# A change to a kernel

A Trainium2 kernel in raw Bass. Each change is traced through the code before it is run; then its result is given, and at the end why.

## The inputs

From the reference program:

~~~python
D_MODEL = 1024
BATCH = 1
SEQ = 256
DEPTH = 2
CHUNK = 64
N_MIXERS = 2
N_SB_LAYERS = (DEPTH + 1) // 2
N_RG_LAYERS = DEPTH // 2
SB_HEADS = 16
SB_HEAD_DIM = D_MODEL // SB_HEADS
Q_BLOCK = 128
RG_WIDTH = D_MODEL
RG_BLOCKS = 16
RG_BLOCK_DIM = RG_WIDTH // RG_BLOCKS
RG_CONV = 4
RG_C = 8.0
D_FF = 4 * D_MODEL
EPS = 1e-6
DEPTH_2 = 1
N_META = 16
CONV_CH = 512
CONV_KERNEL = 31
RWKV_WIDTH = 512
RWKV_HEAD = 64
RWKV_HEADS = RWKV_WIDTH // RWKV_HEAD
RANK_W = 64
RANK_A = 64
RANK_G = 128
N_BRANCH = 2
SHIFT_TOTAL = 3 * RWKV_WIDTH + RANK_W + RANK_A + RANK_G
IN_SPLITS = [CONV_CH, 2 * CONV_CH, 2 * CONV_CH + SHIFT_TOTAL]
IN_TOTAL = 2 * CONV_CH + SHIFT_TOTAL + N_BRANCH * D_MODEL
RWKV_SPLITS = [RWKV_WIDTH, 2 * RWKV_WIDTH, 3 * RWKV_WIDTH, 3 * RWKV_WIDTH + RANK_W, 3 * RWKV_WIDTH + RANK_W + RANK_A]
PEER_HEADS = 8
PEER_NKEYS = 128
PEER_EXPERTS = PEER_NKEYS * PEER_NKEYS
PEER_DHALF = 128
PEER_TOPK = 16
TOK_BLOCK = 256
RMS_EPS = 1e-6
LN_EPS = 1e-5
GN_EPS = 64e-5
def setup_inputs(seed=0):
    out = dict(first_inputs(seed))
    for name, value in second_inputs(seed + 1).items():
        if name != "x":
            out[name + "_2"] = value
    return out
def setup_inputs(seed=0):
    import zlib
    import numpy as np
    out = dict(_drawn_inputs(seed))
    spreads = {}
    factors = {'rg_conv_b': 2.675,
     'rg_b_a': 53.542,
     'rg_b_x': 25.585,
     'g_mix_2': 3.629,
     'conv_b_2': 28.884,
     'conv_ln_g_2': 40.568,
     'conv_ln_b_2': 43.136,
     'w_up_2': 6.665,
     'k_k_2': 18.789,
     'k_a_2': 3.194,
     'gn_g_2': 49.368,
     'gn_b_2': 47.184,
     'g_ffn_2': 25.792,
     'g_final_2': 31.603}
    for name, (base, spread) in spreads.items():
        noise = np.random.default_rng([zlib.crc32(name.encode()), seed]).standard_normal(out[name].shape)
        drawn = base * np.exp(spread * noise) if base else spread * noise
        out[name] = __import__('jax').numpy.asarray(drawn.astype(out[name].dtype))
    for name, factor in factors.items():
        out[name] = (out[name] * factor).astype(out[name].dtype)
    return out
~~~

## The kernel

This version passes the check below. Parts that the changes do not touch are left out, as marked.

~~~python
import math
import concourse.bass as bass
from concourse import mybir
from contextlib import ExitStack
F32 = mybir.dt.float32
F32R = mybir.dt.float32r
U32 = mybir.dt.uint32
ALU = mybir.AluOpType
ACT = mybir.ActivationFunctionType
AX = mybir.AxisListType
P = 128
D = 1024
KT = D // P
SEQ = 256
META = 16
# ... lines 16 to 18 left out
HD = 64
# ... lines 20 to 23 left out
RH = RW // HD
CH = 64
# ... lines 26 to 29 left out
PH = 8
NK = 128
TOPK = 16
SEL = PH * TOPK
EPS, LN_EPS, GN_EPS = 1e-6, 1e-5, 64e-5
DECAY = -math.exp(-0.5)
LEVELS = 6
# ... lines 37 to 44 stand in the diff
N_ROW_DMAS = 27
class Plan:
    def __init__(self):
        self.n, self.at, self.uses = 0, {}, [0] * BANKS
    def add(self, name, bank=None):
        b = self.n % BANKS if bank is None else bank
        self.n += 1
        self.at[name] = (self.n, b, self.uses[b])
        self.uses[b] += 1
    def loop(self, name, rounds, banks, more=0):
        self.at[name] = (self.n, list(banks), [self.uses[b] for b in banks])
# ... lines 56 to 58 left out
def make_plan():
    plan = Plan()
# ... lines 61 to 69 left out
        for tt in range(2):
# ... lines 71 to 108 left out
    for tt in range(3):
        for s in range(3):
            plan.add(f"nat{s}_{tt}")
    for tt in range(3):
# ... lines 113 to 116 left out
        for tt in range(3):
            plan.add(f"Y{lv}_{tt}")
        for tt in range(3):
# ... lines 120 to 122 left out
    for tt in range(3):
# ... lines 124 to 152 left out
    for m in range(5):
        for j in range(4 * m, min(4 * m + 4, 2 * PH)):
            plan.add(f"pq{j}")
        if m:
            plan.add(f"sc0_{m - 1}")
    by_act = [plan.at[f"pq{j}"][1] for j in range(2 * PH - 4, 2 * PH)]
    for tt in range(2):
        for j, name in enumerate(("xn", "hn")):
            for m in range(2):
                plan.add(f"{name}{tt}_{m}", by_act[2 * j + m])
# ... lines 163 to 168 stand in the diff
                      ("up1", 16), ("down1", 16), ("w_rwkv", 7), ("w_conv", 4), ("w_gate", 8),
                      ("rwkv_out", 2), ("conv_out", 2), ("wo2", 4), ("keys", 1), ("w_q", 8)):
    SLOTS[_name] = _at
    _at += _count
# ... lines 173 to 176 left out
UNITS_OF = []
# ... lines 178 to 208 left out
    for n, (s, _, _) in enumerate(UNITS_OF):
        rel[s] = (True, n + 1)
    return rel
def build(nc, x, norm_mix, norm_mlp, mlp_w1, mlp_w2, sb_w_qkv, sb_w_o, rg_w_in, rg_conv_w,
# ... lines 213 to 217 left out
    with ctx:
        def sb(name, shape, dt=F32):
            return ctx.enter_context(nc.sbuf_tensor(name, shape, dt))
        def sem(name):
            return ctx.enter_context(nc.semaphore(name))
        plan = make_plan()
        release = make_release(plan)
        used_at = make_used_at(plan)
        bank = [ctx.enter_context(nc.psum_tensor(f"bank{b}", [P, 512], F32)) for b in range(BANKS)]
# ... lines 227 to 234 left out
        ident = sb("ident", [P, P])
# ... lines 236 to 255 left out
        def overlay(*tensors):
            made, at = [], 0
            with ExitStack() as stack:
                for t in tensors:
                    if isinstance(t, int):
                        stack.enter_context(nc.sbuf_tensor(f"gap{at}_{t}", [P, t - at], F32))
                        at = t
                        continue
                    name, *shape = t
                    made.append([stack.enter_context(nc.sbuf_tensor(f"{name}_{part}", [P, *shape], F32R))
# ... lines 266 to 268 left out
        (w_a, m_hl), _ = overlay(("w_a", UNITS, KT * P), 10240, ("m", KT, SEQ))
        (u_hl,), SPLIT_END = overlay(2 * UNITS * KT * P, ("u", FF // P, SEQ))
        (y_hl, w_d, w_c), _ = overlay(("y", 2 * RT, SEQ), SPLIT_D, ("w_d", UNITS, KT * P), SPLIT_C,
                                      ("w_c", UNITS, KT * P))
        ARENA = 27942
        arena = sb("arena", [P, ARENA])
        def area(at, *shape):
            size = math.prod(shape)
            assert at + size <= ARENA, (at, shape)
            flat = arena[:, at:at + size]
            if len(shape) == 1:
                return flat
            if len(shape) == 2:
                return flat.rearrange("p (a b) -> p a b", b=shape[1])
            return flat.rearrange("p (a b c) -> p a b c", b=shape[1], c=shape[2])
# ... lines 284 to 303 left out
        Nm, NT, X, XT, Y, MT = (area(10296 + 1536 * j, 3, RH, CH) for j in range(6))
# ... lines 305 to 309 left out
        mix, mt2, ct = area(17464, KT, SEQ), area(19512, SEQ), area(19768, RT, SEQ)
        osq, orr = area(25894, RT, SEQ), area(26918, RT, SEQ)
        keyT, pq = area(0, 2 * PH, NK), area(2048, 2 * PH, SEQ)
        hnat, fnat = area(6840, 2, D), area(8888, 2, D)
# ... lines 314 to 338 stand in the diff
            if j < 12:
                return g_arena[:, j - 8, :]
            t = (sq if j < 14 else xT)[:].rearrange("p k n -> p (k n)")
            return t[:, (j % 2) * D:(j % 2 + 1) * D]
        consts_built, pool_chain, act_chain, dve_chain = map(sem, (
            "consts_built", "pool_chain", "act_chain", "dve_chain"))
        x_loaded, rows_loaded, bd_loaded, updown_loaded, gfin_loaded = map(sem, (
            "x_loaded", "rows_loaded", "bd_loaded", "updown_loaded", "gfin_loaded"))
        w_loaded = [sem(f"w_loaded{j}") for j in range(RING)]
        group_done = sem("group_done")
        bank_free = [sem(f"bank_free{b}") for b in range(BANKS)]
        x_ready, sq_ready, mean_ready, rs_ready, h_ready = map(sem, (
            "x_ready", "sq_ready", "mean_ready", "rs_ready", "h_ready"))
        lnz_ready, sp_ready, cum_done, w_ready, o_done, u_step = map(sem, (
            "lnz_ready", "sp_ready", "cum_done", "w_ready", "o_done", "u_step"))
        h_whole, h_high, w_high, w_split, gate_high, y_high, y_split, mix_high = map(sem, (
            "h_whole", "h_high", "w_high", "w_split", "gate_high", "y_high", "y_split", "mix_high"))
        mix_split = sem("mix_split")
        lam_ready, xc_ready, ri_ready, at_ready, m_ready, mroot_ready, y_ready = map(sem, (
            "lam_ready", "xc_ready", "ri_ready", "at_ready", "m_ready", "mroot_ready", "y_ready"))
        zf_ready, kks_ready, lw_ready, kkn_ready, ksq_ready, lp_ready, p_ready, rk_ready, kb_ready = map(sem, (
            "zf_ready", "kks_ready", "lw_ready", "kkn_ready", "ksq_ready", "lp_ready", "p_ready",
            "rk_ready", "kb_ready"))
        mt_ready, yc_ready, st_ready, owk_ready, osq_ready = map(sem, (
            "mt_ready", "yc_ready", "st_ready", "owk_ready", "osq_ready"))
        cy_ready, csq_ready, cin_ready, cin_sig, yb_in, mix_ready = map(sem, (
            "cy_ready", "csq_ready", "cin_ready", "cin_sig", "yb_in", "mix_ready"))
# ... lines 366 to 374 stand in the diff
            return slice(0, TOK) if j == 5 else slice(META, TOK)
        real = slice(META, TOK)
        block = ctx.enter_context(nc.Block())
        def wait_group(eng, name):
            n, b, _ = plan.at[name]
            eng.wait_ge(group_done, n)
            return bank[b]
        def free(name):
            return bank_free[plan.at[name][1]]
        def wait_out(eng, *names):
            for name in names:
                _, b, used = plan.at[name]
                eng.wait_ge(bank_free[b], used + 1)
        def raw_unit(n):
            s, half, kind = UNITS_OF[n]
            w = wring[:, s % RING, :].rearrange("p (k n) -> p k n", n=512 if kind == "wide" else 256)
            if kind == "rows":
                return w[:, 4 * half:4 * half + 4, :]
# ... lines 393 to 398 left out
        def _(sp_):
            def load(s, src, kt, cols):
                if s >= RING:
                    is_split, n = release[s - RING]
                    sp_.wait_ge(w_split if is_split else group_done, n)
                dst = wring[:, s % RING, 0:kt * cols].rearrange("p (k n) -> p k n", n=cols)
                sp_.dma_start(dst, src).then_inc(w_loaded[s % RING], 16)
# ... lines 406 to 431 left out
            for j in range(8):
                c0 = (D if j < 4 else 0) + 256 * (j % 4)
# ... lines 434 to 451 left out
        def _(pool):
            chain = [0]
            def link(ins):
                chain[0] += 1
                ins.then_inc(pool_chain, 1)
                pool.wait_ge(pool_chain, chain[0])
# ... lines 458 to 490 left out
            hs = head_sum[:].rearrange("p (b j) -> p b j", j=HD)
# ... lines 492 to 526 left out
            g.iota(io16[:], [[1, TOPK]], base=0, channel_multiplier=0,
# ... lines 528 to 533 left out
            for s_, w in ((0, rg_w_a), (1, rg_w_x)):
                wv = w[0].rearrange("(k two) i j -> two i k j", two=2)
                for half in range(2):
                    pool.dma_start(bd[half * HD:(half + 1) * HD, s_, :, half * HD:(half + 1) * HD],
                                   wv[half]).then_inc(bd_loaded, 16)
# ... lines 539 to 567 stand in the diff
            a = nc.scalar
            def link(ins):
                chain[0] += 1
                ins.then_inc(act_chain, 1)
                act.wait_ge(act_chain, chain[0])
            def row(t, at, v, r):
                act.dma_start(rows[at:at + r, t, :], v.rearrange("(r p) -> r p", p=P)).then_inc(rows_loaded, 16)
            for v, src in enumerate((norm_mix[0], norm_mix[1], norm_mlp[0], norm_mlp[1], norm_final)):
                row(0, v * KT, src, KT)
            for v in range(CONV):
                row(0, (5 + v) * KT, rg_conv_w[0, v], KT)
            for v, src in enumerate((rg_conv_b[0], rg_b_a[0], rg_b_x[0], rg_lambda[0], g_mix[0], g_ffn[0])):
                row(0, (9 + v) * KT, src, KT)
            act.dma_start(rows[0:CK * RT, 1, :],
                          conv_w[0].rearrange("t (r p) -> (t r) p", p=P)).then_inc(rows_loaded, 16)
            for v, src in enumerate((conv_b[0], conv_ln_g[0], conv_ln_b[0], w0[0], a0[0], k_k[0], k_a[0],
# ... lines 584 to 587 left out
            def split_high(count=1):
                for n in range(split[0], split[0] + count):
                    s = UNITS_OF[n][0]
                    act.wait_ge(w_loaded[s % RING], 16 * (s // RING + 1))
                    if n >= UNITS and n not in (range(UNIT["w_gate"], UNIT["w_gate"] + UNITS)):
                        act.wait_ge(group_done, used_at[n - UNITS])
                    a.activation(unit(n, 0), raw_unit(n), ACT.Copy).then_inc(w_high, 1)
                split[0] += count
            def split_mlp(layer):
                n0 = UNIT[f"up{layer}"]
                with act.Fori(0, MLP_UNITS // 8 - 1, 1) as i:
                    for n in range(n0 + UNITS, n0 + UNITS + 8):
                        s = UNITS_OF[n][0]
                        act.wait_ge(w_loaded[s % RING], i * 16 + 16 * (s // RING + 1))
                        act.wait_ge(group_done, i * 8 + used_at[n - UNITS])
# ... lines 603 to 726 left out
            for tt in range(3):
                n = CH if tt == 0 else P
                for s_ in range(3):
                    pb = wait_group(act, f"nat{s_}_{tt}")
                    a.activation(nat[s_][0:n, tt, :], pb[0:n, :], ACT.Copy,
                                 scale=-1.0 if s_ == 2 else 1.0).then_inc(free(f"nat{s_}_{tt}"), 1)
# ... lines 733 to 738 left out
            for tt in range(3):
                n = CH if tt == 0 else P
                pb = wait_group(act, f"GV_{tt}")
                a.activation(G1[0:n, tt].rearrange("p h s -> p (h s)"), pb[0:n, :], ACT.Copy).then_inc(free(f"GV_{tt}"), 1)
            for c in range(NCH):
                p0 = CH * ((c - 1) % 2) if c else 0
                if c:
                    pb = wait_group(act, f"OA_{c}")
                    a.activation(owk[:, :, (c - 1) * CH:c * CH],
                                      pb[:, 0:RT * CH].rearrange("p (q t) -> p q t", t=CH), ACT.Copy).then_inc(free(f"OA_{c}"), 1)
                pb = wait_group(act, f"U_{c}")
                a.activation(Uc[p0:p0 + CH].rearrange("p h v -> p (h v)"), pb[p0:p0 + CH, :], ACT.Copy).then_inc(free(f"U_{c}"), 1)
# ... lines 751 to 761 left out
            a.activation(y_hl[0][:, 0:RT, :], owk, ACT.Copy).then_inc(y_high, 1)
# ... lines 763 to 768 left out
            a.activation(y_hl[0][:, RT:2 * RT, :], cy, ACT.Copy).then_inc(y_high, 1)
            gates(KT + KT // 2, KT // 2)
            split_high(UNITS)
            for m in range(KT):
                if m % 2:
                    split_high()
                act.wait_ge(mix_ready, m + 1)
                a.activation(h_hl[0][:, m, real], mix[:, m, :], ACT.Copy).then_inc(mix_high, 1)
# ... lines 777 to 812 stand in the diff
            chain = [0]
            v = nc.vector
            def link(ins):
                chain[0] += 1
                ins.then_inc(dve_chain, 1)
                dve.wait_ge(dve_chain, chain[0])
            def mark(ins):
                chain[0] += 1
                ins.then_inc(dve_chain, 1)
            def settle():
                dve.wait_ge(dve_chain, chain[0])
# ... lines 824 to 827 left out
            def norm(j, gain=None, dst=hT):
# ... lines 829 to 838 left out
                for kt in range(KT):
                    ins = v.scalar_tensor_tensor(dst[:, kt, c], xT[:, kt, c], pc(gain, kt), rs[:, 0:n],
                                                 ALU.mult, ALU.mult)
                    ins.then_inc(h_whole if dst is hT else x_ready, 1)
# ... lines 843 to 1161 left out
            def split_branch(i):
                part = slice(RT * i, RT * (i + 1))
                dve.wait_ge(y_high, i + 1)
                v.tensor_tensor(y_hl[1][:, part, :], (owk, cy)[i], y_hl[0][:, part, :].bitcast(F32),
                                ALU.subtract).then_inc(y_split, 1)
# ... lines 1167 to 1192 left out
            for m in range(KT):
                dve.wait_ge(mix_high, m + 1)
                v.tensor_tensor(h_hl[1][:, m, real], mix[:, m, :], h_hl[0][:, m, real].bitcast(F32),
                                ALU.subtract).then_inc(mix_split, 1)
            residual([f"wo2{m}" for m in range(KT)])
            norm(6, 14)
            for m in range(4):
# ... lines 1200 to 1206 stand in the diff
                for r_ in range(src.shape[1]):
# ... lines 1208 to 1334 stand in the diff
            def open_bank(name):
                _, b, used = plan.at[name]
                if used:
                    pe.wait_ge(bank_free[b], used)
                return bank[b]
            def transposed(dst, src, n):
                return nc.tensor.transpose(dst, src, ident[0:n, 0:n])
            pe.wait_ge(consts_built, 1)
            pe.wait_ge(x_loaded, 32)
            for kt in range(KT):
                pb = open_bank(f"xT{kt}")
                cols = slice(kt * P, (kt + 1) * P)
                transposed(pb[:, 0:META], metanat[0:META, cols], META)
                for tt in range(2):
                    last = transposed(pb[:, META + tt * P:META + (tt + 1) * P], xnat[:, tt, cols], P)
                last.then_inc(group_done, 1)
# ... lines 1351 to 1354 left out
            transposed(pb[:, 256:256 + 10 * RT + ZT], rows[0:10 * RT + ZT, 2, :],
                       10 * RT + ZT).then_inc(group_done, 1)
            def norm(j):
                c = norm_cols(j)
                pb = open_bank(f"ms{j}")
                for kt in range(KT):
                    pe.wait_ge(sq_ready, KT * j + kt + 1)
                    last = mm(pb[:, 0:c.stop - c.start], mean_d[:], sq[:, kt, c], start=kt == 0, stop=kt == KT - 1)
                last.then_inc(group_done, 1)
# ... lines 1364 to 1373 left out
            def project(names, phase, moving, ready=None, first=0):
                for g_, name in enumerate(names):
# ... lines 1376 to 1380 left out
                    for kt in range(kts):
# ... lines 1382 to 1384 left out
                        last = products(pb[:, 0:r[0].shape[-1]],
# ... lines 1386 to 1399 left out
            for j in range(4):
                banks = [open_bank(f"v{j}_{tt}") for tt in range(2)]
                for half in range(2):
                    w = split_unit(UNIT["qkv"] + 2 * KT + 2 * j + half)
                    for tt in range(2):
                        for k in range(4):
                            kt = 4 * half + k
                            last = products(banks[tt][:, 0:256],
# ... lines 1408 to 1552 left out
            for c in range(NCH):
# ... lines 1554 to 1557 left out
                if c:
                    pe.wait_ge(st_ready, c)
                    for par_ in range(2):
                        pb = open_bank(f"SA{par_}_{c}")
                        for q in range(4):
                            last = mm(pb[r_, CH * q:CH * (q + 1)], head(kk, 2 * q + par_, c),
# ... lines 1564 to 1566 left out
                    for h in range(RH):
                        h_ = slice(HD * (h % 2), HD * (h % 2 + 1))
                        last = mm(pb[h_, CH * (h // 2):CH * (h // 2 + 1)], old[h_, h // 2, :], head(rZ, h, c),
# ... lines 1570 to 1574 left out
                for h in range(RH):
                    hc = slice(HD * h, HD * (h + 1))
                    mm(block(ps, h), nat[1][r_, tt, hc], nat[0][r_, tt, hc], start=h < 2, stop=False,
                       skip_group_check=True)
                pb = open_bank(f"U_{c}")
                pe.wait_ge(yc_ready, c + 1)
                for h in range(RH):
                    last = mm(pb[r_, CH * h:CH * (h + 1)], XT[r_, tt, h, :], Yc[r_, h, :], start=True, stop=True)
# ... lines 1583 to 1589 left out
                for h in range(RH):
                    last = mm(block(ps, h), nat[2][r_, tt, HD * h:HD * (h + 1)], Uc[r_, h, :],
                              start=False, stop=h >= RH - 2, skip_group_check=True)
                last.then_inc(group_done, 1)
                if c:
                    for h in range(RH):
                        last = mm(block(po, h), Uc[r_, h, :], G3[r_, tt - 1, h, :], start=False,
# ... lines 1597 to 1604 left out
            for name, src, ready in (("lm", cy, cy_ready), ("lv", ct, csq_ready)):
                pe.wait_ge(ready, 1)
                pb = open_bank(name)
                for m in range(RT):
                    last = mm(pb[:, 0:SEQ], mean_c[:], src[:, m, :], start=m == 0, stop=m == RT - 1)
                last.then_inc(group_done, 1)
                first = 0 if name == "lm" else KT
# ... lines 1612 to 1619 left out
            for m in range(4):
                pb = open_bank(f"key{m}")
                for j in range(4):
                    last = transposed(pb[:, j * P:(j + 1) * P], w[:, 4 * m + j, :], P)
                last.then_inc(group_done, 1)
            wait_out(pe, *[f"key{m}" for m in range(4)])
            def scores(tt, m):
                pb = open_bank(f"sc{tt}_{m}")
                wait_out(pe, *[f"pq{j}" for j in range(4 * m, 4 * m + 4)])
                for j in range(4):
                    last = mm(pb[:, j * P:(j + 1) * P], pq[:, 4 * m + j, tt * P:(tt + 1) * P],
                              keyT[:, 4 * m + j, :], start=True, stop=True)
                last.then_inc(group_done, 1)
            for m in range(5):
                if m < 4:
                    project([f"pq{j}" for j in range(4 * m, 4 * m + 4)], "w_q", h_real,
                            ready=h_wait(6) if m == 0 else None, first=4 * m)
                if m:
                    scores(0, m - 1)
            for tt in range(2):
                for name, src in (("xn", hT), ("hn", xT)):
                    for m in range(2):
                        pb = open_bank(f"{name}{tt}_{m}")
                        for j in range(4):
                            last = transposed(pb[:, j * P:(j + 1) * P],
                                              src[:, 4 * m + j, META + tt * P:META + (tt + 1) * P], P)
                        last.then_inc(group_done, 1)
# ... lines 1647 to 1666 stand in the diff
        'w_conv_out_2', 'mu_shift_2', 'w0_2', 'w_up_2', 'a0_2', 'a_up_2', 'g_up_2', 'k_k_2', 'k_a_2',
        'r_k_2', 'gn_g_2', 'gn_b_2', 'w_rwkv_out_2', 'w_o_2', 'g_ffn_2', 'w_q_2', 'sub_keys_2',
        'expert_u_2', 'expert_v_2', 'g_final_2']
def kernel(**inputs):
# ... lines 1671 to 1676 left out
    for name in _INS:
        a = _np.ascontiguousarray(inputs[name])
        arrays[f"in_{name}_dram"] = a
        args.append(nc.dram_tensor(f"in_{name}_dram", a.shape, _mybir.dt.from_np(a.dtype), kind="ExternalInput").ap())
    shape = (1, SEQ, D)
    args.append(nc.dram_tensor("out_0_dram", shape, _mybir.dt.float32, kind="ExternalOutput").ap())
# ... lines 1683 to 1685 left out
~~~

## The check

Each version is built for the chip and then run in the instruction-level simulator with its race detector on. The run must end, and the outputs must be finite and agree with the reference within bounds. A version can fail by a data race, a semaphore race, a deadlock, NaN or inf, wrong values, a read of memory that it has not written, or a refusal by the build. The simulator fills memory that was never written with NaN and refuses most reads of bytes that still belong to an earlier tile.

## Change 1, to the kernel above

~~~diff
--- before.py
+++ after.py
@@ -37,8 +37,10 @@
 RING = 4
 SLOT = 2048
 BANKS = 8
-PE_ROWS = (0, 3, 6, 8, 11, 14)
 GR = 16
+BLOCKS = 8
+BSEL = 32
+PE_SLOTS = tuple(range(1, GR, 2))
 UNITS = 4
 MLP_UNITS = 2 * 2 * FF // 256
 NEG = -3.0e38
@@ -163,6 +165,11 @@
     for m, b in enumerate(b for b in range(BANKS) if b not in by_act):
         plan.add(f"sc1_{m}", b)
     return plan
+def gather_row(b, which, r):
+    g = (2 * b + which) * BSEL + r
+    return g % GR, g // GR
+def pe_row(b, r):
+    return (b * BSEL + r) * len(PE_SLOTS) // GR
 SLOTS = {}
 _at = 0
 for _name, _count in (("qkv", 12), ("wo", 4), ("up0", 16), ("down0", 16), ("rg_in", 8), ("rg_o", 4),
@@ -314,25 +321,22 @@
         g_arena = area(10936, 4, D)
         sc, sc2 = area(15032, 2 * PH, NK), area(17080, 2 * PH, NK)
         cand, cand2 = area(19128, PH, TOPK * TOPK), area(21176, PH, TOPK * TOPK)
+        gfin, squares = area(0, D), area(D, D)
         oh = cand2.rearrange("p h n -> p (h n)").rearrange("p (s k) -> p s k", k=TOPK)
         topv, topf = area(23224, 2 * PH, TOPK), area(23480, 2 * PH, TOPK)
         bv, rowf, colf, i1f, i2f = (area(23736 + 128 * j, PH, TOPK) for j in range(5))
         psm = area(24376, PH)
         gsel, dots, coef = (area(24388 + 256 * j, 2, SEL) for j in range(3))
-        dot16 = area(25156, GR)
-        coef16 = area(25172, GR)
         fsq = area(25188, 4)
         junk = area(25192, D)
         yacc = area(26216, D)
-        gfin = area(17080, D)
-        diag = area(2048, len(PE_ROWS), P)
+        diag = area(2048, len(PE_SLOTS), P)
         y_banks = [[bank[plan.at[f"{name}1_{m}"][1]] for m in range(2)] for name in ("xn", "hn")]
         io16 = sb("io16", [P, TOPK])
         topi = sb("topi", [P, 2 * PH, TOPK], U32)
         bi = sb("bi", [P, PH, TOPK], U32)
         bt, bt2 = sb("bt", [P, PH, TOPK], U32), sb("bt2", [P, PH, TOPK], U32)
         eidx = sb("eidx", [P, 2, SEL], U32)
-        eix = [sb(f"eix{h}", [P, GR], U32) for h in range(2)]
         def grow(j):
             if j < 8:
                 return wring[:, j // 2, (j % 2) * D:(j % 2 + 1) * D]
@@ -366,9 +370,9 @@
         io_ready, eidx_ready, gsel_ready, gsel_exp = map(sem, (
             "io_ready", "eidx_ready", "gsel_ready", "gsel_exp"))
         row_loaded = [sem(f"row_loaded{j}") for j in range(GR)]
-        rows_free, eix_copied, slot_seen, dot_saved, coef_copied, dots_ready, gelu_ready = map(sem, (
-            "rows_free", "eix_copied", "slot_seen", "dot_saved", "coef_copied", "dots_ready", "gelu_ready"))
-        diag_ready, pe_used, y_step = map(sem, ("diag_ready", "pe_used", "y_step"))
+        slot_free = [sem(f"slot_free{j}") for j in range(GR)]
+        slot_seen, dots_ready, gelu_ready, coef_ready, diag_ready = map(sem, (
+            "slot_seen", "dots_ready", "gelu_ready", "coef_ready", "diag_ready"))
         y_ready2, fsum_ready, fin_ready, out_written = map(sem, (
             "y_ready2", "fsum_ready", "fin_ready", "out_written"))
         def norm_cols(j):
@@ -539,29 +543,22 @@
             split_low(UNIT["rg_in"] + UNITS + 1, 3 * KT - UNITS - 1)
             split_low_mlp(1)
             split_low(UNIT["w_rwkv"], N_UNITS - UNIT["w_rwkv"])
-            for tt in range(2):
+            pool.wait_ge(group_done, plan.at["hn1_1"][0])
+            for b in range(BLOCKS):
+                tt, m = b // 4, b % 4
+                pool.wait_ge(eidx_ready, b + 1)
+                pool.sem_inc(slot_seen, 1)
                 for which, table in ((0, expert_u), (1, expert_v)):
-                    first = (2 * tt + which) * (SEL // GR)
-                    if which == 0 and tt == 0:
-                        pool.wait_ge(group_done, plan.at["hn1_1"][0])
-                    with pool.Fori(0, SEL // GR // 2, 1) as i:
-                        if which == 0:
-                            pool.wait_ge(eidx_ready, i + (4 * tt + 1))
+                    for r in range(BSEL):
+                        j, before = gather_row(b, which, r)
+                        if before:
+                            pool.wait_ge(slot_free[j], before)
                             pool.sem_inc(slot_seen, 1)
-                        for half in range(2):
-                            r16 = i * (2 * GR) + (first + half) * GR
-                            pool.wait_ge(rows_free, r16 + 1)
-                            pool.sem_inc(slot_seen, 1)
-                            g.tensor_copy(eix[half][:], eidx[:, tt, bass.ds(i * (2 * GR) + half * GR, GR)]
-                                          ).then_inc(eix_copied, 1)
-                            pool.wait_ge(eix_copied, i * 2 + (first + half + 1))
-                            for j in range(GR):
-                                pool.wait_ge(rows_free, r16 + (j + 1))
-                                pool.sem_inc(slot_seen, 1)
-                                g.indirect_dma_start(
-                                    out=grow(j), out_offset=None, in_=table[0],
-                                    in_offset=bass.IndirectOffsetOnAxis(ap=eix[half][:, j:j + 1], axis=0)
-                                ).then_inc(row_loaded[j], 16)
+                        c = BSEL * m + r
+                        g.indirect_dma_start(
+                            out=grow(j), out_offset=None, in_=table[0],
+                            in_offset=bass.IndirectOffsetOnAxis(ap=eidx[:, tt, c:c + 1], axis=0)
+                        ).then_inc(row_loaded[j], 16)
         @block.scalar
         def _(act):
             chain = [0]
@@ -777,36 +774,48 @@
             norm(6, whole=2, units=True)
             def finish(tt):
                 act.wait_ge(y_ready2, 2 * tt + 1)
-                a.activation(junk, yacc, ACT.Square, accum_out=fsq[:, 0:1]).then_inc(fsum_ready, 1)
+                a.activation(squares, yacc, ACT.Square, accum_out=fsq[:, 0:1]).then_inc(fsum_ready, 1)
                 act.wait_ge(y_ready2, 2 * tt + 2)
                 a.activation(fsq[:, 2:3], fsq[:, 1:2], ACT.Sqrt).then_inc(fsum_ready, 1)
+            def scores_out(m):
+                pb = wait_group(act, f"sc0_{m}")
+                a.activation(sc[:, 4 * m:4 * m + 4, :].rearrange("p a n -> p (a n)"), pb[:, :],
+                             ACT.Copy).then_inc(free(f"sc0_{m}"), 1)
             for m in range(2 * PH):
                 pb = wait_group(act, f"pq{m}")
                 if m < 2 * PH - UNITS:
                     split_high()
                 a.activation(pq[:, m, :], pb[:, 0:SEQ], ACT.Copy).then_inc(free(f"pq{m}"), 1)
+                if m % 4 == 3 and m > 3:
+                    scores_out(m // 4 - 1)
+            scores_out(3)
             for tt in range(2):
                 for dst, nm in ((fnat, "xn"), (hnat, "hn")):
                     for m in range(2):
                         pb = wait_group(act, f"{nm}{tt}_{m}")
                         a.activation(dst[:, tt, 512 * m:512 * (m + 1)], pb[:, :], ACT.Copy).then_inc(free(f"{nm}{tt}_{m}"), 1)
             wait_group(act, "sc1_3")
-            for tt in range(2):
-                for m in range(4):
-                    act.wait_ge(gsel_ready, 4 * tt + m + 1)
-                    g3 = gsel[:, tt, 2 * TOPK * m:2 * TOPK * (m + 1)]
-                    a.activation(g3, g3, ACT.Exp).then_inc(gsel_exp, 1)
-                if tt:
-                    act.wait_ge(eidx_ready, 8)
-                    act.dma_start(gfin, g_final.partition_broadcast(P)).then_inc(gfin_loaded, 16)
+            act.dma_start(gfin, g_final.partition_broadcast(P)).then_inc(gfin_loaded, 16)
+            def exponents(b):
+                act.wait_ge(gsel_ready, b + 1)
+                g3 = gsel[:, b // 4, BSEL * (b % 4):BSEL * (b % 4 + 1)]
+                a.activation(g3, g3, ACT.Exp).then_inc(gsel_exp, 1)
+            exponents(0)
+            for b in range(BLOCKS):
+                if b + 1 < BLOCKS:
+                    exponents(b + 1)
+                tt, c0 = b // 4, BSEL * (b % 4)
+                act.wait_ge(dots_ready, b + 1)
+                a.activation(coef[:, tt, c0:c0 + BSEL], dots[:, tt, c0:c0 + BSEL], ACT.Gelu).then_inc(gelu_ready, 1)
+                act.wait_ge(coef_ready, b + 1)
+                for r in range(BSEL):
+                    j, before = gather_row(b, 1, r)
+                    if j in PE_SLOTS:
+                        act.wait_ge(slot_free[j], before)
+                        a.activation(diag[:, pe_row(b, r) % len(PE_SLOTS), :], ident[:], ACT.Copy,
+                                     scale=coef[:, tt, c0 + r:c0 + r + 1]).then_inc(diag_ready, 1)
+                if b == 3:
                     finish(0)
-                act.wait_ge(dots_ready, tt + 1)
-                a.activation(coef[:, tt, :], dots[:, tt, :], ACT.Gelu).then_inc(gelu_ready, 1)
-                with act.Fori(0, SEL // GR, 1) as i:
-                    act.wait_ge(coef_copied, i + (SEL // GR * tt + 1))
-                    for k, j in enumerate(PE_ROWS):
-                        a.activation(diag[:, k, :], ident[:], ACT.Copy,
-                                     scale=coef16[:, j:j + 1]).then_inc(diag_ready, 1)
             finish(1)
         @block.vector
         def _(dve):
@@ -1200,7 +1209,7 @@
                 pb = wait_group(dve, f"key{m}")
                 v.tensor_copy(keyT[:, 4 * m:4 * m + 4, :].rearrange("p a n -> p (a n)"),
                               pb[:, :]).then_inc(free(f"key{m}"), 1)
-            def top16(vals, idx, src, rest):
+            def first8(vals, idx, src, rest):
                 for r_ in range(src.shape[1]):
                     mark(v.max(vals[:, r_, 0:8], src[:, r_, :]))
                 settle()
@@ -1208,127 +1217,134 @@
                     mark(v.max_index(idx[:, r_, 0:8], vals[:, r_, 0:8], src[:, r_, :]))
                     mark(v.match_replace(rest[:, r_, :], vals[:, r_, 0:8], src[:, r_, :], NEG))
                 settle()
-                for r_ in range(src.shape[1]):
+            def second8(vals, idx, rest):
+                for r_ in range(rest.shape[1]):
                     mark(v.max(vals[:, r_, 8:16], rest[:, r_, :]))
                 settle()
-                for r_ in range(src.shape[1]):
+                for r_ in range(rest.shape[1]):
                     mark(v.max_index(idx[:, r_, 8:16], vals[:, r_, 8:16], rest[:, r_, :]))
                 settle()
-            def choose(tt, m):
+            def choose(b, part):
+                tt, m, n = b // 4, b % 4, BSEL
                 hs, hc = slice(2 * m, 2 * m + 2), slice(4 * m, 4 * m + 4)
-                pb = wait_group(dve, f"sc{tt}_{m}")
-                link(v.tensor_copy(sc[:, hc, :].rearrange("p a n -> p (a n)"), pb[:, :]))
-                dve.sem_inc(free(f"sc{tt}_{m}"), 1)
-                top16(topv[:, hc], topi[:, hc], sc[:, hc], sc2[:, hc])
-                mark(v.tensor_copy(topf[:, hc], topi[:, hc]))
-                for h in (2 * m, 2 * m + 1):
-                    mark(v.tensor_tensor(cand[:, h, :].rearrange("p (i j) -> p i j", j=TOPK),
-                                         topv[:, 2 * h, :].unsqueeze(2).broadcast_to([P, TOPK, TOPK]),
-                                         topv[:, 2 * h + 1, :].unsqueeze(1).broadcast_to([P, TOPK, TOPK]), ALU.add))
+                if part == 0:
+                    if tt:
+                        pb = wait_group(dve, f"sc1_{m}")
+                        v.tensor_copy(sc[:, hc, :].rearrange("p a n -> p (a n)"),
+                                      pb[:, :]).then_inc(free(f"sc1_{m}"), 1)
+                    wait_out(dve, f"sc{tt}_{m}")
+                    first8(topv[:, hc], topi[:, hc], sc[:, hc], sc2[:, hc])
+                elif part == 1:
+                    second8(topv[:, hc], topi[:, hc], sc2[:, hc])
+                    mark(v.tensor_copy(topf[:, hc], topi[:, hc]))
+                    for h in (2 * m, 2 * m + 1):
+                        mark(v.tensor_tensor(cand[:, h, :].rearrange("p (i j) -> p i j", j=TOPK),
+                                             topv[:, 2 * h, :].unsqueeze(2).broadcast_to([P, TOPK, TOPK]),
+                                             topv[:, 2 * h + 1, :].unsqueeze(1).broadcast_to([P, TOPK, TOPK]),
+                                             ALU.add))
+                    settle()
+                elif part == 2:
+                    first8(bv[:, hs], bi[:, hs], cand[:, hs], cand2[:, hs])
+                    second8(bv[:, hs], bi[:, hs], cand2[:, hs])
+                elif part == 3:
+                    g3 = gsel[:, tt, :].rearrange("p (h s) -> p h s", s=TOPK)[:, hs]
+                    link(v.tensor_tensor(g3, bv[:, hs], bv[:, hs, 0:1].broadcast_to([P, 2, TOPK]), ALU.subtract))
+                    dve.sem_inc(gsel_ready, 1)
+                    mark(v.tensor_scalar(bt[:, hs], bi[:, hs], 4, None, ALU.logical_shift_right))
+                    mark(v.tensor_scalar(bt2[:, hs], bi[:, hs], TOPK - 1, None, ALU.bitwise_and))
+                    settle()
+                    mark(v.tensor_copy(rowf[:, hs], bt[:, hs]))
+                    mark(v.tensor_copy(colf[:, hs], bt2[:, hs]))
+                    settle()
+                    index_of(m, rowf, 0, i1f)
+                else:
+                    index_of(m, colf, 1, i2f)
+                    i1, i2 = (t[:, hs].rearrange("p h s -> p (h s)") for t in (i1f, i2f))
+                    link(v.scalar_tensor_tensor(i1, i1, float(NK), i2, ALU.mult, ALU.add))
+                    link(v.tensor_copy(eidx[:, tt, n * m:n * (m + 1)], i1))
+                    dve.sem_inc(eidx_ready, 1)
+            def index_of(m, src, half, dst):
+                n, hs = BSEL, slice(2 * m, 2 * m + 2)
+                o_ = oh[:, n * m:n * (m + 1), :]
+                link(v.tensor_tensor(o_, src[:, hs].rearrange("p h s -> p (h s)").unsqueeze(2).broadcast_to([P, n, TOPK]),
+                                     io16[:].unsqueeze(1).broadcast_to([P, n, TOPK]), ALU.is_equal))
+                for h in range(2):
+                    oo = o_[:, TOPK * h:TOPK * (h + 1), :]
+                    mark(v.tensor_tensor(oo, oo, topf[:, 4 * m + 2 * h + half, :].unsqueeze(1).broadcast_to(
+                        [P, TOPK, TOPK]), ALU.mult))
                 settle()
-                top16(bv[:, hs], bi[:, hs], cand[:, hs], cand2[:, hs])
-                g3 = gsel[:, tt, :].rearrange("p (h s) -> p h s", s=TOPK)[:, hs]
-                link(v.tensor_tensor(g3, bv[:, hs], bv[:, hs, 0:1].broadcast_to([P, 2, TOPK]), ALU.subtract))
-                dve.sem_inc(gsel_ready, 1)
-                mark(v.tensor_scalar(bt[:, hs], bi[:, hs], 4, None, ALU.logical_shift_right))
-                mark(v.tensor_scalar(bt2[:, hs], bi[:, hs], TOPK - 1, None, ALU.bitwise_and))
-                settle()
-                mark(v.tensor_copy(rowf[:, hs], bt[:, hs]))
-                mark(v.tensor_copy(colf[:, hs], bt2[:, hs]))
-                settle()
-                n = 2 * TOPK
-                for src, half, dst in ((rowf, 0, i1f), (colf, 1, i2f)):
-                    o_ = oh[:, n * m:n * (m + 1), :]
-                    link(v.tensor_tensor(o_, src[:, hs].rearrange("p h s -> p (h s)").unsqueeze(2).broadcast_to([P, n, TOPK]),
-                                         io16[:].unsqueeze(1).broadcast_to([P, n, TOPK]), ALU.is_equal))
-                    for h in range(2):
-                        oo = o_[:, TOPK * h:TOPK * (h + 1), :]
-                        mark(v.tensor_tensor(oo, oo, topf[:, 4 * m + 2 * h + half, :].unsqueeze(1).broadcast_to(
-                            [P, TOPK, TOPK]), ALU.mult))
+                link(v.tensor_reduce(dst[:, hs].rearrange("p h s -> p (h s)"), o_, AX.X, ALU.add))
+            def dot_row(b, r):
+                tt, c = b // 4, BSEL * (b % 4) + r
+                j, before = gather_row(b, 0, r)
+                dve.wait_ge(row_loaded[j], 16 * (before + 1))
+                ins = v.tensor_tensor_reduce(out=junk, in0=grow(j), in1=fnat[:, tt, :], scale=1.0, scalar=0.0,
+                                             op0=ALU.mult, op1=ALU.add, accum_out=dots[:, tt, c:c + 1])
+                ins.then_inc(slot_free[j], 1)
+                dve.wait_ge(slot_free[j], before + 1)
+            def share(b):
+                tt, c0 = b // 4, BSEL * (b % 4)
+                g3 = gsel[:, tt, c0:c0 + BSEL].rearrange("p (h s) -> p h s", s=TOPK)
+                dve.wait_ge(gsel_exp, b + 1)
+                link(v.tensor_reduce(psm[:, 0:2], g3, AX.X, ALU.add))
+                link(v.reciprocal(psm[:, 0:2], psm[:, 0:2]))
+                link(v.tensor_tensor(g3, g3, psm[:, 0:2].unsqueeze(2).broadcast_to([P, 2, TOPK]), ALU.mult))
+                dve.wait_ge(gelu_ready, b + 1)
+                link(v.tensor_tensor(coef[:, tt, c0:c0 + BSEL], coef[:, tt, c0:c0 + BSEL],
+                                     gsel[:, tt, c0:c0 + BSEL], ALU.mult))
+                dve.sem_inc(coef_ready, 1)
+            def sum_row(b, r):
+                tt, c = b // 4, BSEL * (b % 4) + r
+                j, before = gather_row(b, 1, r)
+                if j in PE_SLOTS:
+                    return
+                dve.wait_ge(row_loaded[j], 16 * (before + 1))
+                v.scalar_tensor_tensor(yacc, grow(j), coef[:, tt, c:c + 1], yacc, ALU.mult,
+                                       ALU.add).then_inc(slot_free[j], 1)
+                dve.wait_ge(slot_free[j], before + 1)
+            def finish(tt, part):
+                if part == 0:
+                    j, before = gather_row(4 * tt + 3, 1, BSEL - 1)
+                    dve.wait_ge(slot_free[j], before + 1)
+                    for half in range(2):
+                        y_ = yacc[:, 512 * half:512 * (half + 1)]
+                        mark(v.tensor_tensor(y_, y_, y_banks[tt][half][:, :], ALU.add))
                     settle()
-                    link(v.tensor_reduce(dst[:, hs].rearrange("p h s -> p (h s)"), o_, AX.X, ALU.add))
-                i1, i2 = (t[:, hs].rearrange("p h s -> p (h s)") for t in (i1f, i2f))
-                link(v.scalar_tensor_tensor(i1, i1, float(NK), i2, ALU.mult, ALU.add))
-                link(v.tensor_copy(eidx[:, tt, n * m:n * (m + 1)], i1))
-            def share(tt):
-                g3 = gsel[:, tt, :].rearrange("p (h s) -> p h s", s=TOPK)
-                dve.wait_ge(gsel_exp, 4 * (tt + 1))
-                link(v.tensor_reduce(psm, g3, AX.X, ALU.add))
-                link(v.reciprocal(psm, psm))
-                link(v.tensor_tensor(g3, g3, psm.unsqueeze(2).broadcast_to([P, PH, TOPK]), ALU.mult))
-            def dot_rounds(tt, r0, count):
-                first = 2 * tt * (SEL // GR) + r0
-                with dve.Fori(0, count, 1) as i:
-                    for j in range(GR):
-                        dve.wait_ge(row_loaded[j], i * 16 + 16 * (first + 1))
-                        v.tensor_tensor_reduce(out=junk, in0=grow(j), in1=fnat[:, tt, :], scale=1.0, scalar=0.0,
-                                               op0=ALU.mult, op1=ALU.add,
-                                               accum_out=dot16[:, j:j + 1]).then_inc(rows_free, 1)
-                        dve.wait_ge(rows_free, i * GR + (GR * (first + 1) + j + 1))
-                    v.tensor_copy(dots[:, tt, bass.ds(i * GR + r0 * GR, GR)], dot16).then_inc(dot_saved, 1)
-                    dve.wait_ge(dot_saved, i + (SEL // GR * tt + r0 + 1))
-            def sum_rounds(tt, r0, count):
-                first = (2 * tt + 1) * (SEL // GR) + r0
-                n, round0 = len(PE_ROWS), SEL // GR * tt + r0
-                with dve.Fori(0, count, 1) as i:
-                    v.tensor_copy(coef16, coef[:, tt, bass.ds(i * GR + r0 * GR, GR)]).then_inc(coef_copied, 1)
-                    dve.wait_ge(coef_copied, i + (round0 + 1))
-                    for j in range(GR):
-                        if j in PE_ROWS:
-                            continue
-                        dve.wait_ge(row_loaded[j], i * 16 + 16 * (first + 1))
-                        ins = v.scalar_tensor_tensor(yacc, grow(j), coef16[:, j:j + 1], yacc, ALU.mult, ALU.add)
-                        if j - 1 in PE_ROWS:
-                            k = PE_ROWS.index(j - 1)
-                            ins.then_inc(y_step, 1)
-                            dve.wait_ge(y_step, i * n + (n * round0 + k + 1))
-                            dve.wait_ge(pe_used, i * n + (n * round0 + k + 1))
-                            dve.sem_inc(rows_free, 2)
-                        else:
-                            ins.then_inc(rows_free, 1)
-                            dve.wait_ge(rows_free, i * GR + (GR * (first + 1) + j + 1))
-            def pick(tt, m):
-                choose(tt, m)
-                dve.sem_inc(eidx_ready, 1)
+                    dve.sem_inc(y_ready2, 1)
+                elif part == 1:
+                    dve.wait_ge(fsum_ready, 2 * tt + 1)
+                    link(v.tensor_scalar(fsq[:, 1:2], fsq[:, 0:1], 1.0 / D, EPS, ALU.mult, ALU.add))
+                    link(v.reciprocal(fsq[:, 1:2], fsq[:, 1:2]))
+                    dve.sem_inc(y_ready2, 1)
+                else:
+                    dve.wait_ge(fsum_ready, 2 * tt + 2)
+                    dve.wait_ge(gfin_loaded, 16)
+                    link(v.scalar_tensor_tensor(yacc, yacc, fsq[:, 2:3], gfin, ALU.mult, ALU.mult))
+                    dve.sem_inc(fin_ready, 1)
             dve.wait_ge(io_ready, 1)
-            pick(0, 0)
-            dve.sem_inc(rows_free, GR)
-            pick(0, 1)
-            for tt in range(2):
-                wait_out(dve, *[f"{nm}{tt}_{m}" for nm in ("xn", "hn") for m in range(2)])
-                if tt == 0:
-                    for m in range(4):
-                        dot_rounds(0, 2 * m, 2)
-                        if m < 2:
-                            pick(0, m + 2)
-                else:
-                    dot_rounds(1, 0, SEL // GR)
+            for part in range(5):
+                choose(0, part)
+            for b in range(BLOCKS):
+                if b % 4 == 0:
+                    wait_out(dve, *[f"{nm}{b // 4}_{m}" for nm in ("xn", "hn") for m in range(2)])
+                for r in range(BSEL):
+                    dot_row(b, r)
+                    if r % 7 == 6 and b + 1 < BLOCKS:
+                        choose(b + 1, r // 7)
+                    if b == 4 and r in (2, 8, 16):
+                        finish(0, (2, 8, 16).index(r))
                 dve.sem_inc(dots_ready, 1)
-                share(tt)
-                dve.wait_ge(gelu_ready, tt + 1)
-                link(v.tensor_tensor(coef[:, tt, :], coef[:, tt, :], gsel[:, tt, :], ALU.mult))
-                if tt:
-                    dve.wait_ge(out_written, 16 * tt)
-                link(v.memset(yacc, 0.0))
-                if tt == 0:
-                    for m in range(4):
-                        sum_rounds(0, 2 * m, 2)
-                        pick(1, m)
-                else:
-                    sum_rounds(1, 0, SEL // GR)
-                for half in range(2):
-                    y_ = yacc[:, 512 * half:512 * (half + 1)]
-                    mark(v.tensor_tensor(y_, y_, y_banks[tt][half][:, :], ALU.add))
-                settle()
-                dve.sem_inc(y_ready2, 1)
-                dve.wait_ge(fsum_ready, 2 * tt + 1)
-                link(v.tensor_scalar(fsq[:, 1:2], fsq[:, 0:1], 1.0 / D, EPS, ALU.mult, ALU.add))
-                link(v.reciprocal(fsq[:, 1:2], fsq[:, 1:2]))
-                dve.sem_inc(y_ready2, 1)
-                dve.wait_ge(fsum_ready, 2 * tt + 2)
-                dve.wait_ge(gfin_loaded, 16)
-                link(v.scalar_tensor_tensor(yacc, yacc, fsq[:, 2:3], gfin, ALU.mult, ALU.mult))
-                dve.sem_inc(fin_ready, 1)
+                if b + 1 < BLOCKS:
+                    choose(b + 1, 4)
+                share(b)
+                if b == 4:
+                    dve.wait_ge(out_written, 16)
+                if b % 4 == 0:
+                    link(v.memset(yacc, 0.0))
+                for r in range(BSEL):
+                    sum_row(b, r)
+            for part in range(3):
+                finish(1, part)
         @block.tensor
         def _(pe):
             mm = nc.tensor.matmul
@@ -1647,20 +1663,24 @@
             for m in range(4):
                 scores(1, m)
             wait_out(pe, *[f"{name}1_{m}" for name in ("xn", "hn") for m in range(2)])
-            n = len(PE_ROWS)
-            for tt in range(2):
-                for half in range(2):
-                    mm(y_banks[tt][half][:, :], ident[:], hnat[:, tt, 512 * half:512 * (half + 1)],
-                       start=True, stop=True)
-                first = (2 * tt + 1) * (SEL // GR)
-                with pe.Fori(0, SEL // GR, 1) as i:
-                    for k, j in enumerate(PE_ROWS):
-                        pe.wait_ge(diag_ready, i * n + (n * (SEL // GR) * tt + k + 1))
-                        pe.wait_ge(row_loaded[j], i * 16 + 16 * (first + 1))
-                        for half in range(2):
-                            last = mm(y_banks[tt][half][:, :], diag[:, k, :], grow(j)[:, 512 * half:512 * (half + 1)],
-                                      start=False, stop=True, skip_group_check=True)
-                        last.then_inc(pe_used, 1)
+            for b in range(BLOCKS):
+                tt = b // 4
+                if b % 4 == 0:
+                    for half in range(2):
+                        mm(y_banks[tt][half][:, :], ident[:], hnat[:, tt, 512 * half:512 * (half + 1)],
+                           start=True, stop=True)
+                for r in range(BSEL):
+                    j, before = gather_row(b, 1, r)
+                    if j not in PE_SLOTS:
+                        continue
+                    n = pe_row(b, r)
+                    pe.wait_ge(diag_ready, n + 1)
+                    pe.wait_ge(row_loaded[j], 16 * (before + 1))
+                    for half in range(2):
+                        last = mm(y_banks[tt][half][:, :], diag[:, n % len(PE_SLOTS), :],
+                                  grow(j)[:, 512 * half:512 * (half + 1)], start=False, stop=True,
+                                  skip_group_check=True)
+                    last.then_inc(slot_free[j], 1)
 _INS = ['x', 'norm_mix', 'norm_mlp', 'mlp_w1', 'mlp_w2', 'sb_w_qkv', 'sb_w_o', 'rg_w_in', 'rg_conv_w',
         'rg_conv_b', 'rg_w_a', 'rg_b_a', 'rg_w_x', 'rg_b_x', 'rg_lambda', 'rg_w_o', 'norm_final',
         'meta_tokens_2', 'g_mix_2', 'w_in_2', 'conv_w_2', 'conv_b_2', 'conv_ln_g_2', 'conv_ln_b_2',
~~~

### Trace

1. Hunks in order.
   - Constants: `PE_ROWS` goes; `BLOCKS=8`, `BSEL=32` and `PE_SLOTS` = odd slots arrive.
   - `gather_row` and `pe_row` are added.
   - Arena: `gfin` moves to 0..1024, `squares` takes 1024..2048, `diag` grows to 2048..3072; `dot16`, `coef16` and `eix` go.
   - Semaphores: `slot_free[16]` and `coef_ready` replace `rows_free`, `pe_used`, `y_step` and others.
   - GpSimd: unrolled gathers read `eidx` directly.
   - ScalarE: evacuates `sc0_m`, loads `gfin` early, does per-block exp, gelu and diagonals.
   - VectorE: `choose` in five parts, per-row dots and sums, finish of token tile 0 inside block 4.
   - TensorE: per-block diagonal matmuls.

2. Arena. `keyT` is 0..2048 and `pq` 2048..6144. Are `gfin`, `squares` or `diag` written while the scores still read those? ScalarE runs `wait_group(act, "sc1_3")` before the `gfin` DMA and before any diagonal. `sc1_3` is the last group added to the plan, and TensorE matmuls complete in program order, so every read of `keyT` and `pq` is done. `squares` is ScalarE's alone. The old `gfin` at 17080 sat in `sc2`, which VectorE now uses through block 6, so the move is needed. Later buffers keep their places: `junk` 25192..26216, `yacc` 26216..27240, inside 27942.

3. `sc0_m` on ScalarE. Name the first pq bank x. Then pq0..7 take x..x+7, sc0_0 x, pq8..11 x+1..x+4, sc0_1 x+5, pq12..15 x+6, x+7, x, x+1, sc0_2 x+2, sc0_3 x+3. Could ScalarE wait on a score TensorE cannot reach? After pq7 it waits for sc0_0, which needs pq4..7 issued and pq0..3 freed. Weight units through 11 have been split by then. pq14 reuses bank x after that evacuation. The same holds at pq11 and pq15. No cycle. Each `sc` write waits for the same group as the old VectorE copy, so TensorE-side overlap in the arena is unchanged. VectorE's earlier norm and key copies precede pq0 through `h_wait(6)` and the key `wait_out`. VectorE reads `sc` only after `wait_out(dve, "sc0_m")`, met by the completing copy.

4. For tile 1, VectorE copies `sc1_m` itself and increments `bank_free`, then waits for it. All four sc0 waits precede these on VectorE, and `open_bank` on TensorE requires the bank's previous increment first. Those banks are the ones not in `by_act`, x+2..x+5, so a late VectorE read does not meet `y_banks` (x+6, x+7 and x, x+1).

5. Slot counting. g = (2b+which)·32+r, so slot j gets uses 4b, 4b+1 (dots) and 4b+2, 4b+3 (sums). First: b=0, u, r=0 gives slot 0, before 0, no wait. r=16 gives slot 0, before 1, wait for one release. Middle: b=3, v, r=17 gives slot 1, before 15. Last: b=7, v, r=31 gives slot 15, before 31. Every use has one increment: VectorE for dots and even sums, TensorE for odd sums.

6. Can two engines' increments on an odd slot cross? Use k is gathered only after `pool.wait_ge(slot_free[j], before)`, and its consumer waits `row_loaded[j]` ≥ 16(before+1). The chain is consumer, GpSimd, DMA, next consumer, so increments are totally ordered. VectorE's wait for before+1 after a dot cannot be overtaken by TensorE, which needs a diagonal that follows `coef_ready`. One DMA per slot is in flight, which satisfies the Trainium skill's DMA page warning about sharing a completion semaphore.

7. Diagonal reuse. pe_row = (32b+r)//2: r=1 gives 0, r=3 gives 1, r=17 gives 8, so `diag[k]` always pairs with slot 2k+1. Before r=17, ScalarE waits `slot_free[1]` ≥ 4b+3, which includes TensorE's release of use 4b+2. Before r=1 of block b the threshold 4b+2 lies beyond use 4b-1's release at 4b. A later increment needs that very diagonal, so it cannot overtake the wait. `diag_ready` counts to 128 in the order of TensorE's n+1.

8. Gather indices. `eidx[:, tt, c:c+1]` is written by a linked copy, followed by `dve.sem_inc(eidx_ready, 1)`; GpSimd waits b+1. Each column is written once, so no copy is needed. Slots 0..15 overlay the weight ring, `g_arena`, `sq` and `xT`; the `hn1_1` group wait that protected them remains, now ahead of the loop.

9. VectorE schedule. r%7==6 selects 6, 13, 20, 27 for parts 0..3; part 4 follows the dots. The split `first8`/`second8` keeps a `settle` after each dependent stage; part 1 settles `cand`, part 3 settles `rowf`/`colf`. `oh[:, 32m:32m+32]` covers exactly heads 2m and 2m+1 of `cand2`, already consumed. `dots` is written directly, and the wait on `slot_free` after each row precedes `dots_ready`.

10. Deadlock between ScalarE and VectorE? `exponents(b+1)` waits `gsel_ready`, produced at r=27 of block b's dots, before `dots_ready`. `share(b)` then needs exp and gelu, both issued by then. ScalarE enters `finish(0)` after block 3's diagonals; VectorE supplies `y_ready2` at block 4, r=2, with gathers enabled by `choose(4, 4)` in block 3. The parts at r=8 and r=16 alternate with `fsum_ready` 1 and 2. ScalarE then reaches block 4's gelu. No cycle.

11. Final sums. `finish(0,0)` waits `slot_free[15]` ≥ 16, TensorE's last tile-0 release; slot 15's next increment is VectorE's own at r=15. Meanwhile TensorE may start `y_banks[1]`, other banks. `yacc` is untouched by dots, and its memset at b=4 follows `out_written` 16. Tile 1 uses 32, `y_ready2` 3 and 4. The output DMA lines are left out; VectorE's counts toward them are unchanged.

12. Operand legality. Odd slots put slot 13 in `sq` on TensorE for the first time; its declaration is left out, but `sq` already feeds `mm` beside `mean_d`, and `sb` defaults to F32. The semaphores grow by 11 net, and the printed total stays under the 256 on the core, of which some are reserved.

13. No fault is established. The riskiest new access is ScalarE's diagonal overwrite, closed by `act.wait_ge(slot_free[j], before)`; the next is `gfin` over `keyT`, closed by the `sc1_3` wait. The forecast is a pass, with the remaining doubt in unprinted declarations.

Verdict before the run: it passes the check (chance of passing: 83 in 100).

### Result

The version passed the check. It also gave the right result on a Trainium2 chip.

## Why change 1 passed

A near version failed with a data race:

~~~text
RaceCondition: Single-core race (core 0)
WRITE(arena) without proper synchronization with prior op WRITE(arena) which is Activation instruction #727, but this WRITE is only synchronized with Activation instructions through #726.
Prior Instruction I-4932 : ACT Activation wait:S[y_ready2]>=1 out=[dt.float32@arena_set+25192:[[27942, 128], [1, 1024]], dt.float32@arena_set+25188:[[27942, 128], [1, 1]]] in=[dt.float32@arena_set+26216:[[27942, 128], [1, 1024]], 0, 1, 0] func=ActivationFunctionType.Square  update:S[fsum_ready]++1
[cut]
~~~

From that version to this one:

~~~diff
--- before.py
+++ after.py
@@ -322,5 +322,5 @@
         sc, sc2 = area(15032, 2 * PH, NK), area(17080, 2 * PH, NK)
         cand, cand2 = area(19128, PH, TOPK * TOPK), area(21176, PH, TOPK * TOPK)
-        gfin = area(0, D)
+        gfin, squares = area(0, D), area(D, D)
         oh = cand2.rearrange("p h n -> p (h n)").rearrange("p (s k) -> p s k", k=TOPK)
         topv, topf = area(23224, 2 * PH, TOPK), area(23480, 2 * PH, TOPK)
@@ -775,5 +775,5 @@
             def finish(tt):
                 act.wait_ge(y_ready2, 2 * tt + 1)
-                a.activation(junk, yacc, ACT.Square, accum_out=fsq[:, 0:1]).then_inc(fsum_ready, 1)
+                a.activation(squares, yacc, ACT.Square, accum_out=fsq[:, 0:1]).then_inc(fsum_ready, 1)
                 act.wait_ge(y_ready2, 2 * tt + 2)
                 a.activation(fsq[:, 2:3], fsq[:, 1:2], ACT.Sqrt).then_inc(fsum_ready, 1)
~~~

The easiest break is the scratch output of ScalarE's squaring. `finish(0, 0)` now runs on VectorE after `dot_row(4, 2)`, and its part 1, with `dve.wait_ge(fsum_ready, 2 * tt + 1)`, comes only after `dot_row(4, 8)`. Rows 3 to 8 of block 4 therefore run with nothing holding them behind ScalarE's Square, and each writes `out=junk`.

The near version squared into `junk`. Its message names that Square: it waits `y_ready2` ≥ 1, writes 1024 columns from 25192, which is `junk`, and updates `fsum_ready`. The second writer is cut off; it is likely one of those `dot_row` instructions.

Here `squares = area(D, D)` gives the Square columns 1024..2048, which no VectorE instruction writes at that stage. `keyT` held them earlier; `wait_group(act, "sc1_3")` stands before the first use, and `sc1_3` is the last group in the plan, behind all score matmuls.

In the kernel before the change, sharing `junk` was safe: VectorE waited for `fsum_ready` in tile 0's tail, and tile 1's dots came after it. The deciding rule, from the code and the message: two engines' writes to the same bytes need a wait between them.

The trace in hindsight. The forecast was right. Step 2 decided it: "`squares` is ScalarE's alone", together with the `sc1_3` wait that clears `keyT`. It did not ask why `junk` had to be given up; step 11 noted that `yacc` is untouched by dots but not that `junk` is written by every one of them between parts 0 and 1, and step 13 ranked the diagonals as the riskiest access instead. Step 3's count of weight units split rests partly on left-out lines, as do step 11's output DMA and step 12's declaration of `sq`. The simulator pass settles those doubts for the simulator, and the chip result was right too.

To carry over. When a tail step that signals another engine is moved into the middle of a later loop, list every buffer the other engine writes between the signal and the reply, scratch outputs included, and check that the loop's own rows do not write them.
